# A change to a kernel

A Trainium2 kernel in raw Bass. Each change is traced through the code before it is run; then its result is given, and at the end why.

## The inputs

From the reference program:

~~~python
D_MODEL = 2048
BATCH = 1
SEQ = 256
DEPTH = 1
DIFF_HEADS = 8
DIFF_D = 64
NSA_HEADS = 8
NSA_KV = 2
NSA_GROUP = NSA_HEADS // NSA_KV
NSA_DK = 128
NSA_DV = 128
CMP_LEN = 32
CMP_STRIDE = 16
CMP_HIDDEN = 256
SLC_LEN = 64
SLC_TOPK = 16
WINDOW = 512
N_BUCKETS = 32
MAX_DISTANCE = 128
D_FF = 5632
CONV_W = 3
Q_BLOCK = 128
EPS = 1e-6
NEG = -1e30
FORCE = 1e30
TINY = 1e-30
DIFF_QK = DIFF_HEADS * 2 * DIFF_D
DIFF_V = DIFF_HEADS * 2 * DIFF_D
NSA_Q = NSA_HEADS * NSA_DK
NSA_K = NSA_KV * NSA_DK
NSA_V = NSA_KV * NSA_DV
N_GATES = NSA_HEADS * 3
SPLIT_SIZES = (DIFF_QK, DIFF_QK, DIFF_V, NSA_Q, NSA_K, NSA_V, NSA_K, NSA_V, NSA_K, NSA_V, N_GATES)
IN_COLS = 2 * DIFF_QK + DIFF_V + NSA_Q + 3 * (NSA_K + NSA_V) + N_GATES
MIX_WIDTH = DIFF_HEADS * 2 * DIFF_D + NSA_HEADS * NSA_DV
ATTN_WIDTH = D_MODEL // 2
HEAD_DIM = 64
N_Q_HEADS = ATTN_WIDTH // HEAD_DIM
N_KV_HEADS = 2
GROUP = N_Q_HEADS // N_KV_HEADS
KV_WIDTH = N_KV_HEADS * HEAD_DIM
WINDOW_2 = 128
BLOCK = 128
def setup_inputs(seed=0):
    out = dict(first_inputs(seed))
    for name, value in second_inputs(seed + 1).items():
        if name != "x":
            out[name + "_2"] = value
    return out
def setup_inputs(seed=0):
    import zlib
    import numpy as np
    out = dict(_drawn_inputs(seed))
    spreads = {}
    factors = {'lambda_q2': 8.0,
     'cmp_pos_k': 8.0,
     'conv_b': 5.884,
     'rnn_lb_logits_2': 8.0,
     'rnn_norm_gain_2': 3.908}
    for name, (base, spread) in spreads.items():
        noise = np.random.default_rng([zlib.crc32(name.encode()), seed]).standard_normal(out[name].shape)
        drawn = base * np.exp(spread * noise) if base else spread * noise
        out[name] = __import__('jax').numpy.asarray(drawn.astype(out[name].dtype))
    for name, factor in factors.items():
        out[name] = (out[name] * factor).astype(out[name].dtype)
    return out
~~~

## The kernel

This version passes the check below. Parts that the changes do not touch are left out, as marked.

~~~python
import math
import numpy as np
import concourse.bass as bass
from concourse import mybir
from contextlib import ExitStack
F32 = mybir.dt.float32
F32R = mybir.dt.float32r
I32 = mybir.dt.int32
ALU = mybir.AluOpType
ACT = mybir.ActivationFunctionType
AX = mybir.AxisListType
P = 128
D = 2048
S = 256
TT = S // P
KC = D // P
# ... lines 17 to 20 left out
HN = 8
NKV = 2
GATES = HN * 3
NB_BUCKETS = 32
CMP_LEN, CMP_STRIDE, HID = 32, 16, 256
NC = (S - CMP_LEN) // CMP_STRIDE + 1
# ... lines 27 to 38 left out
WIDE = 64
# ... lines 40 to 43 left out
NW = 512
TC = TILE // NW
# ... lines 46 to 51 left out
IN2_BLOCKS += [("tok", C_IR, NW), ("tok", C_IR + NW, NW), ("tok", C_GR, NW), ("tok", C_GR + NW, NW)]
IN2_FIRST = [sum(8 if kind == "tok" else 4 for kind, _, _ in IN2_BLOCKS[:k]) for k in range(len(IN2_BLOCKS))]
IN2_TILES = 88
FEAT_NO = {k: sum(b[0] == "feat" for b in IN2_BLOCKS[:k]) for k in range(len(IN2_BLOCKS)) if IN2_BLOCKS[k][0] == "feat"}
TOK_NO = {k: sum(b[0] == "tok" for b in IN2_BLOCKS[:k]) for k in range(len(IN2_BLOCKS)) if IN2_BLOCKS[k][0] == "tok"}
IN2_BANKS = [(2 * (k % 2), 2 * (k % 2) + 1) for k in range(14)] + [(0, 2), (3, 0), (2, 3)]
WINDOW_AT = {24 + 3 * s // 2: s for s in range(HA)}
LEVEL_AT = {60 + 2 * e: e for e in range(8)}
VALUES_AT = 76
MIX2_BANK = (0, 1, 6, 7, 4, 5, 2, 3)
IN1_BLOCKS = [("feat", C_KC, 256), ("feat", C_VC, 256), ("feat", C_KS, 256), ("feat", C_KW, 256),
              ("tok", C_VS, 256), ("feat", C_NQ, 256), ("tok", C_VW, 256 + GATES)]
IN1_BLOCKS += [("feat", C_NQ + 256 * i, 256) for i in range(1, 4)] + [("tok", C_DV, NW)]
for _i in range(4):
    IN1_BLOCKS += [("feat", C_DQ + 256 * _i, 256), ("feat", C_DK + 256 * _i, 256)]
IN1_BLOCKS += [("tok", C_DV + NW, NW)]
IN1_FIRST = [sum(8 if kind == "tok" else 4 for kind, _, _ in IN1_BLOCKS[:k]) for k in range(len(IN1_BLOCKS))]
IN1_TILES = 96
REGION1_TILES = IN1_TILES + 32
IN1_FEAT = {k: sum(b[0] == "feat" for b in IN1_BLOCKS[:k]) for k in range(len(IN1_BLOCKS)) if IN1_BLOCKS[k][0] == "feat"}
IN1_TOK = {k: sum(b[0] == "tok" for b in IN1_BLOCKS[:k]) for k in range(len(IN1_BLOCKS)) if IN1_BLOCKS[k][0] == "tok"}
BRANCH_AT = {34 + 2 * r: r for r in range(2 * HN)}
DIFF_AT = {70: 0, 73: 1, 76: 2, 79: 3, 82: 4, 85: 5, 90: 6, 93: 7}
DIFF_TURN = {76: 0, 79: 1, 82: 2, 84: 3, 87: 4, 90: 5, 95: 6, 98: 7}
DIFF_WEIGHED = {n + (6 if r < 3 else 5): r for n, r in DIFF_AT.items()}
DIFF_OUT = {79: (0,), 82: (1,), 85: (2,), 86: (3,), 98: (4, 5), 101: (6, 7)}
DIFF_SQUARES = {n + (4 if n < 87 else 3): heads for n, heads in DIFF_OUT.items()}
DIFF_PLACE = [(7, 0)] * 5 + [(7, 256), (4, 0), (4, 256)]
CMP_AT = {16: (0, 1), 20: (2, 3), 25: (4, 5), 29: (6, 7), 34: (8, 9), 38: (10, 11), 42: (12, 13), 46: (14, 15)}
CMP_OUT = {66: 0, 68: 1, 70: 2, 72: 3, 73: 4, 74: 5, 75: 6, 76: 7}
SLOTS_AT = {92: 0, 93: 1, 94: 2, 95: 3}
DIFF_BANK = (4, 5, 6, 7)
NORMED = {"out1": 0, "down1b": 1, "out2": 2, "down2b": 3}
HELD = 4
PIECES = 6
LAST = slice(3 * NW, 4 * NW)
LAST_BANK = {"out1": 6, "down1b": 6, "out2": 2, "down2b": 6}
TURN_BANK = {"n2": (2, 3, 4, 5, 6, 7, 2, 3), "n3": (2, 3, 4, 5, 6, 7, 2, 3), "n4": (4, 5, 6, 7, 2, 3, 4, 5)}
FIRST = {"up1a": 4, "in2": 5, "up2a": 4}
def in1_block(n):
    k = max(k for k in range(len(IN1_BLOCKS)) if IN1_FIRST[k] <= n)
    return k, n - IN1_FIRST[k]
def out1_tile(n):
    m = n - IN1_TILES
    if m < 16:
        return [(0, q) for q in range(6)][m] if m < 6 else [(1, q) for q in range(6)][m - 6] if m < 12 else ((m - 12) // 2, 6 + m % 2)
    return m // 8, m % 8
OUT1_END = {109: 0, 111: 1, 119: 2}
def in2_block(n):
    k = max(k for k in range(len(IN2_BLOCKS)) if IN2_FIRST[k] <= n)
    return k, n - IN2_FIRST[k]
class Gemm:
    def __init__(self, kind, first, blocks, tiles, acc=0, turned=0):
        self.kind, self.first, self.blocks, self.tiles, self.acc = kind, first, blocks, tiles, acc
        self.turned = turned
def plan():
    out, n, acc, up = {}, 0, 0, 0
# ... lines 109 to 112 left out
    for name, kind, blocks, tiles in order:
# ... lines 114 to 126 left out
def shape_constants():
# ... lines 128 to 142 left out
    ends = np.zeros((P, TT, NC), np.float32)
    for t in range(TT):
        for n in range(NC):
# ... lines 146 to 152 left out
    for n, ln in enumerate(LEVELS[:5]):
# ... lines 154 to 158 left out
def build(nc, w, out, scratch, roots):
# ... lines 160 to 162 left out
    def ev(name):
        if name not in sems:
            sems[name] = ctx.enter_context(nc.semaphore(name))
        return sems[name]
    with ctx:
# ... lines 168 to 185 left out
        vc4 = sb("vc4", [P, NKV, P])
# ... lines 187 to 195 left out
        KCV = sb("KCV", [P, 4, S], F32, mixer1)
# ... lines 197 to 200 left out
        branch_out = sb("branch_out", [P, HN, S], F32, mixer1)
# ... lines 202 to 204 left out
        keepc = sb("keepc", [P, 2, TT, NC], F32, mixer1)
# ... lines 206 to 222 left out
        pcT = KCV[:, 0:2, :]
# ... lines 224 to 234 left out
        sig_g = sb("sig_g", [P, TT, NW], F32, mixer2)
# ... lines 236 to 252 left out
        def spans_of(e, first=0, heads=HR):
            n = (HR * S) >> e
            at = slice(n // HR * first, n // HR * (first + heads))
# ... lines 256 to 261 left out
        both = ExitStack()
# ... lines 263 to 269 left out
        PS = ctx.enter_context(nc.psum_tensor("PS", [P, 8, 512], F32))
# ... lines 271 to 275 left out
        GAIN = {"n1": 0, "n2": 16, "n3": 32, "n4": 48, "attn": 64, "subln": 72, "rnn": 73, "one": 74}
        C_LB = 76
        def gain_of(turn, c):
            if turn == "mix1":
                at = GAIN["subln"] if c < HD else GAIN["one"]
            elif turn == "mix2":
                at = GAIN["attn"] + c if c < 8 else GAIN["rnn"]
            else:
                at = GAIN[turn] + c
            return cols[:, at:at + 1]
        def src_of(turn, t, c):
            if turn == "mix1":
                return DV[:, t, c * P:(c + 1) * P]
            if turn == "mix2":
# ... lines 290 to 297 left out
        def width(name, b):
            return NW
        def used(n):
            return n + SPLITS
        def tok_order(eng, name, tile, take, before, defer, extra, ahead, beside=None):
# ... lines 303 to 333 left out
        def place(name, i, b):
            if i is None:
                return b * NW, b, b % 2, width(name, b)
            return i * (2 * NW) + b * NW, i * 2 + b, b, NW
        def span(start, size):
            return slice(start, start + size) if isinstance(start, int) else bass.ds(start, size)
# ... lines 340 to 364 left out
        def in1_tok_dst(k):
            return (VS[:, :, :], VWG[:, :, :], DV[:, :, 0:NW], DV[:, :, NW:2 * NW])[IN1_TOK[k]]
# ... lines 367 to 377 left out
        def tok_dst(k):
            return (KV[:, :, :], IR[:, :, 0:NW], IR[:, :, NW:2 * NW], GR[:, :, 0:NW], GR[:, :, NW:2 * NW])[TOK_NO[k]]
        block = ctx.enter_context(nc.Block())
        @block.sync
        def _(sp):
# ... lines 383 to 414 left out
            for n in range(REGION1_TILES):
# ... lines 416 to 420 left out
                else:
                    b, q = out1_tile(n)
                    chunks, wd, row = TC, NW, (TC * q + 8) % KC
                    src = w["w_out"][0][row * P:(row + TC) * P, b * NW:(b + 1) * NW]
# ... lines 425 to 442 left out
            for k in range(PIECES):
                sp.wait_ge(ev("resid"), 3 * PIECES + k + 1)
                t, at = (0, slice(1024 * k, 1024 * k + 1024)) if k < 2 else (1, slice(512 * (k - 2), 512 * (k - 1)))
# ... lines 446 to 448 left out
        def _(pool):
# ... lines 450 to 458 left out
            for j, nm in enumerate(("lambda_q1", "lambda_q2", "lambda_k1", "lambda_k2")):
# ... lines 460 to 498 left out
            pool.memset(blocks[:, :, :, :, NC:NC + 1].rearrange("p v l g c -> p (v l g) c"), 0.0).then_inc(ev("blocks_done"), 1)
            for v in range(2):
                pool.wait_ge(ev("in1_rooted"), v + 1)
                for g in range(NKV):
                    for a in range(2):
                        src = KCV[:, 2 * v + g, 16 * a:16 * a + 16 * NC].rearrange("p (c b) -> p b c", b=16)
                        add = posT[:, v, 16 * a:16 * a + 16].rearrange("p (b o) -> p b o", o=1).broadcast_to((P, 16, NC))
                        pool.tensor_tensor(blocks[:, v, 16 * a:16 * a + 16, g, 0:NC], src, add, ALU.add).then_inc(ev("blocks_done"), 1)
            pool.wait_ge(ev("blocks_done"), 9)
            for j, nm in enumerate(("cmp_k_w2", "cmp_v_w2")):
# ... lines 509 to 549 left out
        def _(act):
# ... lines 551 to 568 left out
            def passage(name, nxt, turn, nth):
# ... lines 570 to 576 left out
                split_turned(turn, range(0, 8), TURN_BANK[turn])
                if nxt == "in2":
                    first_tile(nxt, 4)
                split_turned(turn, range(8, KC), TURN_BANK[turn])
                squares_of_x(nth, (1,))
            def tok(name, dst, before=None, defer=False, beside=None):
                g = G[name]
                junk = PS[:, 4 * (1 - g.turned):4 * (1 - g.turned) + 4, :]
                def tile(i, b, j, n):
                    s = b * g.tiles + j
                    wd = TC * (width(name, b) if i is None else NW)
# ... lines 588 to 591 left out
                def take(i, b):
# ... lines 593 to 604 left out
                    for t in range(TT):
                        last = nc.scalar.activation(dst[:, t, span(col, wd)], PS[:, 4 * g.turned + 2 * bank + t, 0:wd], ACT.Copy)
# ... lines 607 to 612 left out
            def squares_of_x(n, pieces):
                for k in pieces:
# ... lines 615 to 617 left out
                    half_ = slice(at * 1024, (at + 1) * 1024)
# ... lines 619 to 626 left out
            def split_turned(turn, chunks=range(KC), banks=range(8)):
                for c in chunks:
                    act.wait_ge(ev("turned_" + turn), c // 2 + 1)
                    nc.scalar.activation(actT[:, c, 0:S], PS[:, banks[c // 2], (c % 2) * S:(c % 2 + 1) * S], ACT.Copy,
                                         scale=gain_of(turn, c)).then_inc(ev("acthi_" + turn), 1)
            def feat(name, conv, before=None, beside=None):
# ... lines 633 to 641 left out
                def low_sums(i, s):
                    act.wait_ge(ev("tile_used"), used(i * FT + (g.first + FT)))
                    nc.scalar.activation(lowsum, PS[:, 4 * (s ^ g.turned):4 * (s ^ g.turned) + 4, S:2 * S], ACT.Copy).then_inc(ev("low_out"), 1)
# ... lines 645 to 696 left out
            split_turned("n1", range(8))
            for j in range(AHEAD):
                act.wait_ge(ev(f"landed{j}"), 16)
                nc.scalar.activation(whi[:, j, :], stage[:, j, :], ACT.Copy).then_inc(ev("hi_done"), 1)
                if j < 2:
                    split_turned("n1", range(8 + 4 * j, 12 + 4 * j))
# ... lines 703 to 714 left out
            def branch_exp(r):
                act.wait_ge(ev("branch_max"), r + 1)
                for q, (lo, hi) in enumerate(((0, P), (P, SK))):
# ... lines 718 to 725 left out
            def branches_out(h):
                act.wait_ge(ev("branch_pv_mm"), 2 * h + 2)
                nc.scalar.activation(branch_out[:, h, :], PS[:, 6, 0:S], ACT.Copy).then_inc(ev("branch_o"), 1)
            def diff_exp(r):
                act.wait_ge(ev("diff_max"), r + 1)
                for m in range(2):
                    for q, (lo, hi) in enumerate(((0, P), (P, SK))):
# ... lines 733 to 759 left out
            def compressed_exp():
                act.wait_ge(ev("cmp_shift"), 1)
                some = pcs[:, :, :, :].rearrange("p t h c -> p (t h) c")[:, :, 0:NC]
                nc.scalar.activation(some, some, ACT.Exp).then_inc(ev("cmp_exp"), 1)
            def compressed_turned(k):
                act.wait_ge(ev("pc_mm"), k + 1)
                nc.scalar.activation(pcT[:, k, :], PS[:, 7, S:2 * S], ACT.Copy).then_inc(ev("pc_out"), 1)
            def branch_high(i):
                act.wait_ge(ev("tile_used"), used(IN1_FIRST[-1] + i + 1))
                for h in (2 * i, 2 * i + 1):
                    act.wait_ge(ev("branch_sum"), h + 1)
                    nc.scalar.activation(actT[:, h, 0:S], branch_out[:, h, :], ACT.Copy).then_inc(ev("acthi_mix1"), 1)
# ... lines 772 to 777 left out
            def out1_squares(b, end):
# ... lines 779 to 781 left out
                for t in range(TT):
                    last = nc.scalar.activation(work[:, t * NW:(t + 1) * NW], PS[:, 2 * (b % 2) + 4 * (b // 2) + t, :], ACT.Square,
# ... lines 784 to 832 left out
            passage("out1", "up1a", "n2", 1)
# ... lines 834 to 837 left out
            passage("down1b", "in2", "n3", 2)
# ... lines 839 to 852 left out
            def sigmoids(g):
# ... lines 854 to 856 left out
                hs = slice(4 * g, 4 * g + 4)
# ... lines 858 to 860 left out
            def gate_sigmoid(g):
# ... lines 862 to 866 left out
                nc.scalar.activation(sig_g[:, :, :], GR[:, :, g * NW:(g + 1) * NW], ACT.Sigmoid).then_inc(ev("sig_g"), 1)
            def window_exp(s):
                act.wait_ge(ev("max2"), s + 1)
                for q, (lo, hi) in enumerate(((0, P), (P, SK))):
# ... lines 871 to 884 left out
            def blocks_out():
                act.wait_ge(ev("level_out"), 5)
                for q in range(P // NARROW):
                    at = slice(q * NARROW, (q + 1) * NARROW)
# ... lines 889 to 913 left out
            for n in range(FIRST["in2"], IN2_TILES + AHEAD):
# ... lines 915 to 941 left out
                if n in (89, 90):
                    split_turned("mix2", range(6 * (n - 89), 6 * (n - 88)), MIX2_BANK)
# ... lines 944 to 949 left out
            def last_chunks(j):
                if j == 2:
                    split_turned("mix2", range(12, KC), MIX2_BANK)
            tok("out2", "squares", beside=last_chunks)
            passage("out2", "up2a", "n4", 3)
# ... lines 955 to 961 left out
        def _(dve):
# ... lines 963 to 967 left out
            def tok(name, add, before=None, extra=None, beside=None):
                g = G[name]
                def tile(i, b, j, n):
                    s = b * g.tiles + j
                    wd = TC * (width(name, b) if i is None else NW)
# ... lines 973 to 975 left out
                def take(i, b):
                    col, nb, bank, wd = place(name, i, b)
                    if add:
                        dve.wait_ge(ev("tile_used"), used((nb + 1) * g.tiles + g.first))
                        for t in range(TT):
                            last = nc.vector.tensor_tensor(yacc[:, t, span(col, wd)], PS[:, 4 * g.turned + 2 * bank + t, 0:wd],
# ... lines 982 to 991 left out
            def feat(name, conv, before=None, beside=None):
# ... lines 993 to 1001 left out
                def join(i, s):
                    dve.wait_ge(ev("low_out"), i + (g.acc + 1))
                    to = pre[:, :, 2:2 + S] if conv else lowsum
                    nc.vector.tensor_tensor(to, PS[:, 4 * (s ^ g.turned):4 * (s ^ g.turned) + 4, 0:S], lowsum, ALU.add).then_inc(ev("pre_done"), 1)
# ... lines 1006 to 1077 left out
            def split_turned(turn, chunks=range(KC), banks=range(8)):
                for c in chunks:
                    dve.wait_ge(ev("acthi_" + turn), c // 2 * 2 + 2)
                    nc.vector.scalar_tensor_tensor(actT[:, c, S:2 * S], PS[:, banks[c // 2], (c % 2) * S:(c % 2 + 1) * S],
                                                   gain_of(turn, c), actT[:, c, 0:S].bitcast(F32),
                                                   ALU.mult, ALU.subtract).then_inc(ev("actlo_" + turn), 1)
# ... lines 1084 to 1096 left out
                    if nxt is not None:
                        first_tile(nxt, 1)
                dve.wait_ge(ev("part"), 5 * n + 4 + t)
                nc.vector.scalar_tensor_tensor(small[:, 2 + t:3 + t], parts[:, t, 3:4], 1.0 / D, small[:, 22 + t:23 + t],
                                               ALU.mult, ALU.add).then_inc(ev("var"), 1)
                weighed = nc.vector.tensor_tensor(yacc[:, t, LAST], yacc[:, t, LAST] if add else psum, grow[:, LAST], ALU.mult)
                if add:
                    me(weighed)
                else:
                    weighed.then_inc(ev("acc_free"), 1)
                    dve.wait_ge(ev("acc_free"), g.acc + 6 + t)
                if add and nxt is not None:
                    first_tile(nxt, 2)
                dve.wait_ge(ev("rstd"), {0: 4, 1: 7, 2: 13, 3: 16}[n] + t)
            def residual(name, t, at):
                nc.vector.scalar_tensor_tensor(x[:, t, at], yacc[:, t, at], small[:, 4 + t:5 + t], x[:, t, at],
                                               ALU.mult, ALU.add).then_inc(ev("resid"), 1)
            def passage(name, add, nxt, turn):
                dve.wait_ge(ev("grow_in"), 16 * (NORMED[name] + 1))
                first_parts(name)
                last_part(name, add, 0)
                residual(name, 0, slice(0, 1024))
                first_tile(nxt, 0)
                if not add:
                    first_tile(nxt, 1)
                residual(name, 0, slice(1024, D))
                last_part(name, add, 1, nxt)
                for q in range(3):
                    residual(name, 1, slice(q * NW, (q + 1) * NW))
                split_turned(turn, range(0, 8), TURN_BANK[turn])
                residual(name, 1, LAST)
                if nxt == "in2":
                    first_tile(nxt, 3)
                    split_turned(turn, range(8, 12), TURN_BANK[turn])
                    first_tile(nxt, 4)
                else:
                    first_tile(nxt, 2)
                    split_turned(turn, range(8, 12), TURN_BANK[turn])
                    first_tile(nxt, 3)
                split_turned(turn, range(12, KC), TURN_BANK[turn])
            def me(ins):
                then(dve, "dve", ins)
            def nothing():
                pass
            dve.sem_inc(ev("lo_done"), STAGES)
            dve.sem_inc(ev("acc_free"), 2)
            dve.sem_inc(ev("pre_done"), 2)
            dve.sem_inc(ev("g_lo"), 1)
            dve.wait_ge(ev("urow_mm"), 1)
            nc.vector.memset(urow[:, S:SK], NEG).then_inc(ev("urow"), 1)
            nc.vector.tensor_copy(urow[:, 0:S], PS[0:16, 5, 0:S]).then_inc(ev("urow"), 1)
            dve.wait_ge(ev("vecs_mm"), 1)
            me(nc.vector.tensor_copy(cols[:, 0:74], PS[:, 7, 0:74]))
            me(nc.vector.tensor_scalar(cols[:, 72:73], cols[:, 72:73], 1.0 - LAM_INIT, None, ALU.mult))
            nc.vector.memset(cols[:, 74:75], 1.0).then_inc(ev("gains"), 1)
            split_turned("n1", range(8))
            for j in range(AHEAD):
                dve.wait_ge(ev("hi_done"), j + 1)
                nc.vector.tensor_tensor(wlo[:, j, :], stage[:, j, :], whi[:, j, :].bitcast(F32), ALU.subtract).then_inc(ev("lo_done"), 1)
                if j < 2:
                    split_turned("n1", range(8 + 4 * j, 12 + 4 * j))
# ... lines 1158 to 1195 left out
            flat_p = pcs[:, :, :, :].rearrange("p t h c -> p (t h) c")[:, :, 0:NC]
# ... lines 1197 to 1236 left out
            def diff_weigh(r):
# ... lines 1238 to 1243 left out
                for q, (lo, hi) in enumerate(((0, P), (P, SK))):
                    last = nc.vector.tensor_scalar(probs[:, lo:hi], scores[:, 0, lo:hi], st[:, 8 + q:9 + q], None, ALU.mult)
                me(last)
                for q, (lo, hi) in enumerate(((0, P), (P, SK))):
# ... lines 1248 to 1268 left out
            def wide(k):
                return flat_c[:, k, :].rearrange("p (n o) -> p n o", o=1).broadcast_to((P, HN * TT, NC))
            def masked(src, k, op):
                for t in range(TT):
                    mask = keepc[:, k, t, :].rearrange("p (o c) -> p o c", o=1).broadcast_to((P, HN, NC))
                    last = nc.vector.tensor_tensor(pcs[:, t, :, 0:NC], src[:, t, :, 0:NC], mask, op)
                me(last)
            def compressed_taken():
                dve.wait_ge(ev("kc_mm"), 1)
                nc.vector.tensor_copy(kcT[:, :], PS[:, 7, 0:32])
                nc.vector.tensor_copy(vc4[:, :, :].rearrange("p g d -> p (g d)"), PS[:, 7, S:2 * S]).then_inc(ev("kc_out"), 1)
            def logits_taken():
                dve.wait_ge(ev("cmp_mm"), 1)
                nc.vector.tensor_copy(logitsT.rearrange("p k t q -> p (k t q)"), PS[:, 7, :]).then_inc(ev("logits_out"), 1)
            def compressed_scores():
                dve.wait_ge(ev("keep_in"), 48)
                dve.wait_ge(ev("constants_set"), 3)
                dve.wait_ge(ev("logits_mm"), 1)
                raw = PS[:, 7, :].rearrange("p (t h c) -> p t h c", h=HN, t=TT)
                for t in range(TT):
                    mask = keepc[:, 0, t, :].rearrange("p (o c) -> p o c", o=1).broadcast_to((P, 4, NC))
                    for g in range(NKV):
                        last = nc.vector.scalar_tensor_tensor(pcs[:, t, 4 * g:4 * g + 4, 0:NC],
                                                              raw[:, t, 4 * g:4 * g + 4, 16 * g:16 * g + NC],
                                                              small[:, 4 + t:5 + t], mask, ALU.mult, ALU.mult)
                me(last)
                masked(pcs, 1, ALU.add)
                me(nc.vector.tensor_reduce(flat_c[:, 0, :], flat_p, AX.X, ALU.max))
                nc.vector.tensor_tensor(flat_p, flat_p, wide(0), ALU.subtract).then_inc(ev("cmp_shift"), 1)
            def compressed_probs():
                dve.wait_ge(ev("cmp_exp"), 1)
                masked(pcs, 0, ALU.mult)
                me(nc.vector.tensor_reduce(flat_c[:, 1, :], flat_p, AX.X, ALU.add))
                me(nc.vector.tensor_scalar(flat_c[:, 1, :], flat_c[:, 1, :], TINY, None, ALU.max))
                me(nc.vector.reciprocal(flat_c[:, 1, :], flat_c[:, 1, :]))
                me(nc.vector.tensor_tensor(cst[:, 2, :, :], cst[:, 1, :, :], gate[:, :, :, 0], ALU.mult))
                nc.vector.tensor_tensor(flat_p, flat_p, wide(2), ALU.mult).then_inc(ev("cmp_probs"), 1)
            def compressed_added(h):
                dve.wait_ge(ev("cmp_o_mm"), h + 1)
                dve.wait_ge(ev("branch_o"), h + 1)
                nc.vector.tensor_tensor(branch_out[:, h, :], PS[:, 7, S:2 * S], branch_out[:, h, :], ALU.add).then_inc(ev("branch_sum"), 1)
            def branch_low(i):
                dve.wait_ge(ev("acthi_mix1"), 2 * i + 2)
                for h in (2 * i, 2 * i + 1):
                    nc.vector.tensor_tensor(actT[:, h, S:2 * S], branch_out[:, h, :], actT[:, h, 0:S].bitcast(F32), ALU.subtract)\
                        .then_inc(ev("actlo_mix1"), 1)
            def out1_weighed(b):
                dve.wait_ge(ev("grow_in"), 16)
                dve.wait_ge(ev("part"), b + 1)
                for t in range(TT):
                    last = nc.vector.tensor_tensor(yacc[:, t, b * NW:(b + 1) * NW], PS[:, 2 * (b % 2) + 4 * (b // 2) + t, :],
                                                   grow[:, b * NW:(b + 1) * NW], ALU.mult)
                last.then_inc(ev("acc_free"), 1)
            for n in range(AHEAD, REGION1_TILES):
                wd = region1_width(n)
                dve.wait_ge(ev("hi_done"), n + 1)
                nc.vector.tensor_tensor(wlo[:, n % SPLITS, 0:wd], stage[:, n % STAGES, 0:wd],
                                        whi[:, n % SPLITS, 0:wd].bitcast(F32), ALU.subtract).then_inc(ev("lo_done"), 1)
                if n - 3 in CMP_OUT:
                    compressed_added(CMP_OUT[n - 3])
                for r in DIFF_OUT.get(n - 3, ()):
                    diff_take(r)
                if n in (109, 110):
                    diff_low(n - 107)
                if n in (99, 100):
                    diff_low(n - 99)
                if n in DIFF_WEIGHED:
                    diff_weigh(DIFF_WEIGHED[n])
# ... lines 1337 to 1379 left out
            passage("out1", False, "up1a", "n2")
# ... lines 1381 to 1386 left out
            passage("down1b", True, "in2", "n3")
# ... lines 1388 to 1405 left out
            def forgets(g):
                hs = slice(4 * g, 4 * g + 4)
# ... lines 1408 to 1415 left out
            def keys(g):
                hs = slice(4 * g, 4 * g + 4)
# ... lines 1418 to 1485 left out
            def gate_silu(g):
                gr = GR[:, :, g * NW:(g + 1) * NW]
# ... lines 1488 to 1497 left out
            for n in range(FIRST["in2"], IN2_TILES + AHEAD):
# ... lines 1499 to 1542 left out
                if n in (89, 90):
                    split_turned("mix2", range(6 * (n - 89), 6 * (n - 88)), MIX2_BANK)
# ... lines 1545 to 1548 left out
            def last_chunks(j):
                if j == 2:
                    split_turned("mix2", range(12, KC), MIX2_BANK)
            gated(1)
            tok("out2", False, beside=last_chunks)
            passage("out2", False, "up2a", "n4")
# ... lines 1555 to 1560 left out
            for t in range(TT):
                last_part("down2b", True, t)
                for at in (slice(0, 1024), slice(1024, 2048)) if t == 0 else [slice(512 * q, 512 * q + 512) for q in range(4)]:
                    residual("down2b", t, at)
        @block.tensor
        def _(pe):
            def chunk(o, lhs, k, s, c, t, ends):
                h, l = whi[:, s, c * NW:(c + 1) * NW], wlo[:, s, c * NW:(c + 1) * NW]
# ... lines 1569 to 1576 left out
                        if t == 0:
                            pe.wait_ge(ev("lo_done"), base + (j + 1 + STAGES))
                        for c in range(TC):
                            last = chunk(PS[:, LAST_BANK[name] + t, :], lhs, TC * j + c, (base + j) % SPLITS, c, t, j == T - 1)
                        if t == 1:
                            last.then_inc(ev("tile_used"), 1)
                    if t == 0:
                        last.then_inc(ev("half_tile"), 1)
            def turn_chunks(turn, cs, t=0):
                for c in cs:
                    o = PS[:, TURN_BANK[turn][c // 2], c % 2 * S:c % 2 * S + S]
                    at = slice(c * P, (c + 1) * P)
                    last = nc.tensor.transpose(o[:, t * P:(t + 1) * P], x[:, t, at], ident[:, :])
                    if t == 1 and c % 2:
                        last.then_inc(ev("turned_" + turn), 1)
            def passage(name, turn):
                n = NORMED[name]
                pe.wait_ge(ev("resid"), PIECES * n + 2)
                turn_chunks(turn, range(0, 10))
                if name == "down1b":
                    for _ in range(2):
                        turn_chunks(turn, range(0, 10))
                pe.wait_ge(ev("resid"), PIECES * n + 3)
                turn_chunks(turn, range(0, 4), t=1)
                turn_chunks(turn, range(10, 12))
                pe.wait_ge(ev("resid"), PIECES * n + 4)
                turn_chunks(turn, range(4, 8), t=1)
                pe.wait_ge(ev("resid"), PIECES * n + 5)
                turn_chunks(turn, range(8, 12), t=1)
            def last_chunks(turn):
                n = {"n2": 0, "n3": 1, "n4": 2}[turn]
                pe.wait_ge(ev("actlo_" + turn), 4)
                turn_chunks(turn, range(12, KC))
                pe.wait_ge(ev("resid"), PIECES * n + 6)
                turn_chunks(turn, range(12, KC), t=1)
            def tok(name, lhs, up=None, turned=None, extra=None, between=None):
                g, pairs = G[name], PAIRS[name]
                T = g.tiles
                def one(i, b, base):
                    _, nb, bank, wd = place(name, i, b)
                    pe.wait_ge(ev("acc_free"), nb + (g.acc + 1))
                    ends = name in NORMED and i is None and b == g.blocks - 1
                    for j in range(T - HELD if ends else T):
                        if between is not None and b == 0:
                            between(j)
                        if turned is not None and b == 0:
                            pe.wait_ge(ev("actlo_" + turned), max(4, TC * (j + 1)))
                        if up is not None and b == 0 and j == T - (2 if up.startswith("up2") else 1):
                            pe.wait_ge(ev("g_lo"), 1 + G[up].acc + G[up].blocks)
                        s = (b * T + j) % SPLITS
                        pe.wait_ge(ev("lo_done"), base + (j + 1 + STAGES))
                        for c in range(TC):
                            for t in range(TT):
                                last = chunk(PS[:, 4 * g.turned + 2 * bank + t, 0:wd], lhs, TC * j + c, s, c, t, j == T - 1)
# ... lines 1631 to 1635 left out
                    pe.wait_ge(ev("g_lo"), G[up].acc + G[up].blocks)
                if between is not None:
                    pairs = 0
                elif name in NORMED and pairs:
                    pairs -= 1
                if pairs:
                    with pe.Fori(0, pairs) as i:
                        for b in range(2):
                            one(i, b, i * (2 * T) + (g.first + b * T))
                for b in range(2 * pairs, g.blocks):
                    if extra is not None:
                        extra(b)
                    one(None, b, g.first + b * T)
            def feat(name, down=None, turned=None):
                g = G[name]
                def one(i, s):
                    new = turned is not None and isinstance(i, int) and i == 0
                    pe.wait_ge(ev("pre_done"), i + (g.acc + 1))
                    if s == 1 and down is not None:
                        pe.wait_ge(ev("acc_free"), 2 + G[down].acc + G[down].blocks)
                    for j in range(FT):
                        if new and j == 1:
                            last_chunks(turned)
                        pe.wait_ge(ev("lo_done"), i * FT + (g.first + j + 1 + STAGES))
                        for c in range(FC):
                            k = j % (FT // 2) * FC + c
                            if new and j < FT // 2:
                                pe.wait_ge(ev("actlo_" + turned), k + 1)
                            for f in range(2):
                                o = PS[:, 4 * (s ^ g.turned) + 2 * (j // (FT // 2)) + f, :]
                                at = slice(c * FW + f * P, c * FW + (f + 1) * P)
                                nc.tensor.matmul(o, whi[:, j % SPLITS, at], actT[:, k, :], start=k == 0, stop=False)
                            for f in range(2):
                                o = PS[:, 4 * (s ^ g.turned) + 2 * (j // (FT // 2)) + f, :]
                                at = slice(c * FW + f * P, c * FW + (f + 1) * P)
                                last = nc.tensor.matmul(o[:, S:2 * S], wlo[:, j % SPLITS, at], actT[:, k, 0:S],
                                                        start=False, stop=k == KC - 1)
                        last.then_inc(ev("tile_used"), 1)
                if turned is not None:
                    one(0, 0)
                    one(1, 1)
                with pe.Fori(1 if turned is not None else 0, g.blocks // 2) as r:
                    for s in range(2):
                        one(r * 2 + s, s)
            def turn(name, ready, n):
                for c in range(KC):
                    if name == "n1" and c == 10:
                        pe.wait_ge(ev("urow"), 2)
                    if name == "n1" and c == 14:
                        pe.wait_ge(ev("gains"), 1)
                    for t in range(TT):
                        at = (c % 2) * S + t * P
# ... lines 1688 to 1697 left out
            turn("n1", "x_in", 32)
# ... lines 1699 to 1712 left out
            def in1_tile(n):
# ... lines 1714 to 1724 left out
                if kind == "feat":
                    for c in range(FC):
                        at_k = FC * j + c
                        for f in range(2):
                            o, at = PS[:, bank + f, :], slice(c * FW + f * P, c * FW + (f + 1) * P)
                            nc.tensor.matmul(o, whi[:, s, at], actT[:, at_k, :], start=at_k == 0, stop=False)
                        for f in range(2):
                            o, at = PS[:, bank + f, :], slice(c * FW + f * P, c * FW + (f + 1) * P)
# ... lines 1733 to 1747 left out
            def out1_here(n):
# ... lines 1749 to 1762 left out
                tok_tile(2 * (b % 2) + 4 * (b // 2), n % SPLITS, NW, TC * q).then_inc(ev("tile_used"), 1)
# ... lines 1764 to 1786 left out
                for i in range(4):
                    for g in range(NKV):
                        for a in range(2):
                            last = nc.tensor.matmul(PS[32 * i:32 * i + 16, 7, S + g * P:S + (g + 1) * P],
                                                    hid[:, 1, a, g * 16:g * 16 + 16], w2[:, 1, a, :], start=a == 0, stop=a == 1)
                last.then_inc(ev("kc_mm"), 1)
            def compressed_logits():
                pe.wait_ge(ev("kc_out"), 1)
                for g in range(NKV):
                    for i in range(4):
                        last = nc.tensor.matmul(PS[32 * i:32 * i + 32, 7, g * S:(g + 1) * S], kcT[:, :], NQ[:, 4 * g + i, :],
                                                start=True, stop=True)
                last.then_inc(ev("cmp_mm"), 1)
            def logits_turn():
                pe.wait_ge(ev("logits_out"), 1)
                for t in range(TT):
                    for g in range(NKV):
                        last = nc.tensor.transpose(PS[:, 7, t * S + g * P:t * S + (g + 1) * P], logitsT[:, g, t, :], ident[:, :])
                last.then_inc(ev("logits_mm"), 1)
            def compressed_turn(k):
                pe.wait_ge(ev("cmp_probs"), 1)
                if k:
                    pe.wait_ge(ev("pc_out"), k)
                for t in range(TT):
                    last = nc.tensor.transpose(PS[:, 7, S + t * P:S + (t + 1) * P],
                                               pcs[:, t, 4 * k:4 * k + 4, :].rearrange("p h c -> p (h c)"), ident[:, :])
                last.then_inc(ev("pc_mm"), 1)
            def compressed_values(h):
                pe.wait_ge(ev("pc_out"), 2)
                if h:
                    pe.wait_ge(ev("branch_sum"), h)
                rows = slice(32 * (h % 4), 32 * (h % 4) + NC)
                nc.tensor.matmul(PS[:, 7, S:2 * S], vc4[rows, h // 4, :], pcT[rows, h // 4, :], start=True, stop=True)\
                    .then_inc(ev("cmp_o_mm"), 1)
            def branch_scores(r):
                h, kind = r // 2, r % 2
                pe.wait_ge(ev("in1_join"), 5 + h // 2)
                pe.wait_ge(ev("in1_rooted"), 3 + kind)
                if r >= 1:
                    pe.wait_ge(ev("branch_max"), r)
                q, k, o = NQ[:, h, :], KSW[:, 2 * kind + h // (HN // NKV), :], PS[:, 4, :]
                nc.tensor.matmul(o[:, 0:P], q[:, 0:P], k[:, 0:P], start=True, stop=True)
                nc.tensor.matmul(o[:, P:SK], q[:, P:S], k[:, 0:S], start=True, stop=True).then_inc(ev("branch_log_mm"), 1)
            def branch_turn(r):
                pe.wait_ge(ev("branch_probs"), r + 1)
                if r >= 1:
                    pe.wait_ge(ev("branch_pt_out"), r)
                for b in range(3):
                    last = nc.tensor.transpose(PS[:, 5, b * P:(b + 1) * P], scores[:, r % 2, b * P:(b + 1) * P], ident[:, :])
                last.then_inc(ev("branch_pt_mm"), 1)
            def branch_values(r):
                h, kind = r // 2, r % 2
                pe.wait_ge(ev("branch_pt_out"), r + 1)
                if r == 0:
                    pe.wait_ge(ev("in1_tok"), 4)
                if kind == 0 and h >= 1:
                    pe.wait_ge(ev("branch_o"), h)
                at = h // (HN // NKV) * P
                v, pt = [(VS, VWG)[kind][:, t, at:at + P] for t in range(TT)], probsT[:, r % 2, :]
                nc.tensor.matmul(PS[:, 6, 0:S], v[0], pt[:, 0:S], start=kind == 0, stop=False)
                nc.tensor.matmul(PS[:, 6, P:S], v[1], pt[:, S:SK], start=False, stop=kind == 1)\
                    .then_inc(ev("branch_pv_mm"), 1)
            def diff_scores(r):
# ... lines 1850 to 1855 left out
                for first, end, keys in ((0, P, P), (P, S, S)):
                    for m in range(2):
                        rows = slice(64 * m, 64 * m + 64)
                        last = nc.tensor.matmul(PS[:, 4 + m, first:first + keys], DQK[rows, 0, r, first:end],
                                                DQK[rows, 1, r, 0:keys], start=True, stop=True)
                last.then_inc(ev("diff_log_mm"), 1)
            def diff_turn(r):
                pe.wait_ge(ev("diff_probs"), r + 1)
                if r == 0:
                    pe.wait_ge(ev("branch_o"), HN)
# ... lines 1866 to 1870 left out
            def diff_values(r):
                pe.wait_ge(ev("diff_pt_out"), r + 1)
                pe.wait_ge(ev("in1_tok"), 6 if r < 4 else 8)
                if r == 0:
                    pe.wait_ge(ev("branch_sum"), HN)
# ... lines 1876 to 1898 left out
            for n in range(REGION1_TILES - HELD):
# ... lines 1900 to 1927 left out
                if n in CMP_OUT:
                    compressed_values(CMP_OUT[n])
                if n in (95, 105):
                    diff_chunks(n // 105)
                if n < IN1_TILES:
                    in1_tile(n)
                else:
                    out1_here(n)
            held_tiles("out1", actT, REGION1_TILES - 8)
            passage("out1", "n2")
            feat("up1a", turned="n2")
            tok("down1a", gT1, "up1a")
            feat("up1b", "down1a")
            tok("down1b", gT1, "up1b")
            passage("down1b", "n3")
            def in2_tile(n):
                k, j = in2_block(n)
                kind, _, wd = IN2_BLOCKS[k]
                banks, s = IN2_BANKS[k], n % SPLITS
                if j == 0 and k == 14:
                    pe.wait_ge(ev("in2_join"), FEAT_NO[12] + 1)
                elif j == 0 and k > 14:
                    pe.wait_ge(ev("in2_tok"), 2 * TOK_NO[k - 2] + 2)
                elif k < 14 and j == 0 and k >= 2:
                    if k - 2 in FEAT_NO:
                        pe.wait_ge(ev("in2_join"), FEAT_NO[k - 2] + 1)
                    else:
                        pe.wait_ge(ev("in2_tok"), 2 * TOK_NO[k - 2] + 2)
                if k == 0 and j == 2:
                    last_chunks("n3")
                if k == 0:
                    pe.wait_ge(ev("actlo_n3"), TC * (j + 1))
                pe.wait_ge(ev("lo_done"), G["in2"].first + n + 1 + STAGES)
                if kind == "feat":
                    for c in range(FC):
                        at_k = FC * j + c
                        for f in range(2):
                            o, at = PS[:, banks[f], :], slice(c * FW + f * P, c * FW + (f + 1) * P)
                            nc.tensor.matmul(o, whi[:, s, at], actT[:, at_k, :], start=at_k == 0, stop=False)
                        for f in range(2):
                            o, at = PS[:, banks[f], :], slice(c * FW + f * P, c * FW + (f + 1) * P)
                            last = nc.tensor.matmul(o[:, S:2 * S], wlo[:, s, at], actT[:, at_k, 0:S], start=False, stop=at_k == KC - 1)
                else:
                    for t in range(TT):
                        if t == 1 and j == 0 and k >= 14:
                            pe.wait_ge(ev("in2_tok"), 2 * TOK_NO[k - 1] + 1)
                        for c in range(TC):
                            at_k = TC * j + c
                            h, l = whi[:, s, c * wd:(c + 1) * wd], wlo[:, s, c * wd:(c + 1) * wd]
                            o = PS[:, banks[t], 0:wd]
                            ah, al = actT[:, at_k, t * P:(t + 1) * P], actT[:, at_k, S + t * P:S + (t + 1) * P]
                            nc.tensor.matmul(o, ah, h, start=at_k == 0, stop=False)
                            nc.tensor.matmul(o, ah, l, start=False, stop=False)
                            last = nc.tensor.matmul(o, al, h, start=False, stop=at_k == KC - 1)
                        if t == 0 and j == 7 and k >= 13:
# ... lines 1983 to 1992 left out
            def window_pair(p):
# ... lines 1994 to 1998 left out
                for first, last, keys in ((0, P, P), (P, S, S)):
                    for u in range(2):
                        rows = slice(64 * u, 64 * u + 64)
                        done = nc.tensor.matmul(PS[:, 4 + 2 * u, first:first + keys], QAT[rows, p, first:last],
                                                KD[rows, 2 * p // (HA // NKV), 0:keys], start=True, stop=True)
# ... lines 2004 to 2013 left out
            def window_values(p):
                pe.wait_ge(ev("pt_out2"), 2 * p + 2)
                v = P + 2 * p // (HA // NKV) * 64
                for u in range(2):
                    for q, b, rows in ((0, 0, 0), (1, 1, 0), (1, 2, 1)):
                        for half in range(2):
                            last = nc.tensor.matmul(PS[64 * half:64 * half + 64, 5 + 2 * u, SK + 64 * q:SK + 64 * q + 64],
                                                    probsT2[:, u, b * P + 64 * half:b * P + 64 * half + 64], KV[:, rows, v:v + 64],
                                                    start=rows == 0, stop=b != 1)
                    last.then_inc(ev("pv_mm2"), 1)
            def level(e):
# ... lines 2025 to 2033 left out
                if e == 0:
                    for r in range(HR * TT):
                        for q in range(P // NARROW):
                            at = slice(r % TT * P + q * NARROW, r % TT * P + (q + 1) * NARROW)
# ... lines 2038 to 2050 left out
                elif e == 6:
                    for r in range(HR * TT):
                        h, at = r // TT, r % TT * P
                        rows = slice(r % TT * WIDE, (r % TT + 1) * WIDE)
                        last = nc.tensor.matmul(PS[rows, 7, h * WIDE:(h + 1) * WIDE], key[:, h, at:at + WIDE],
# ... lines 2056 to 2062 left out
            def square(bank, keys, queries):
                for r in range(HR * TT):
                    for q in range(P // NARROW):
                        at = slice(r % TT * P + q * NARROW, r % TT * P + (q + 1) * NARROW)
# ... lines 2067 to 2069 left out
            def values(g):
# ... lines 2071 to 2074 left out
                for r in range(8 * g, 8 * g + 8):
                    h, t = r // TT, r % TT
                    v, o = slice(h * P, (h + 1) * P), PS[:, 6 - 2 * g + r % 8 // 4, r % 4 * P:(r % 4 + 1) * P]
# ... lines 2078 to 2115 left out
            tok("out2", actT, turned="mix2", between=last_turned)
            passage("out2", "n4")
            feat("up2a", turned="n4")
# ... lines 2119 to 2144 left out
~~~

## The check

Each version is built for the chip and then run in the instruction-level simulator with its race detector on. The run must end, and the outputs must be finite and agree with the reference within bounds. A version can fail by a data race, a semaphore race, a deadlock, NaN or inf, wrong values, a read of memory that it has not written, or a refusal by the build. The simulator fills memory that was never written with NaN and refuses most reads of bytes that still belong to an earlier tile. The race detector takes semaphore waits and drains, with what follows from them, as order. Queue order serves between TensorE's matmuls and transposes, except in the row-tile case below; on another engine it does not order a compute instruction's write after an earlier compute instruction's read, whatever the distance. It also counts as data races, when nothing orders them, two engines on one PSUM bank and 32-partition quadrant, reads included; two matmuls from different row tiles of one tiling mode into one bank and quadrant; and two Pool instructions in which different Q7 cores both read or both write the same 16 partitions, the cores being counted from each operand's start partition. A wait on an engine's compute instruction covers its earlier compute instructions. Most reads of SBUF or PSUM bytes last written under another tensor's name are refused, padding included.

## Change 1, to the kernel above

~~~diff
--- before.py
+++ after.py
@@ -78,7 +78,7 @@
 DIFF_SQUARES = {n + (4 if n < 87 else 3): heads for n, heads in DIFF_OUT.items()}
 DIFF_PLACE = [(7, 0)] * 5 + [(7, 256), (4, 0), (4, 256)]
 CMP_AT = {16: (0, 1), 20: (2, 3), 25: (4, 5), 29: (6, 7), 34: (8, 9), 38: (10, 11), 42: (12, 13), 46: (14, 15)}
-CMP_OUT = {66: 0, 68: 1, 70: 2, 72: 3, 73: 4, 74: 5, 75: 6, 76: 7}
+CMP_OUT = {66: 0, 69: 1, 72: 2, 75: 3}
 SLOTS_AT = {92: 0, 93: 1, 94: 2, 95: 3}
 DIFF_BANK = (4, 5, 6, 7)
 NORMED = {"out1": 0, "down1b": 1, "out2": 2, "down2b": 3}
@@ -1303,10 +1303,12 @@
                 me(nc.vector.reciprocal(flat_c[:, 1, :], flat_c[:, 1, :]))
                 me(nc.vector.tensor_tensor(cst[:, 2, :, :], cst[:, 1, :, :], gate[:, :, :, 0], ALU.mult))
                 nc.vector.tensor_tensor(flat_p, flat_p, wide(2), ALU.mult).then_inc(ev("cmp_probs"), 1)
-            def compressed_added(h):
-                dve.wait_ge(ev("cmp_o_mm"), h + 1)
-                dve.wait_ge(ev("branch_o"), h + 1)
-                nc.vector.tensor_tensor(branch_out[:, h, :], PS[:, 7, S:2 * S], branch_out[:, h, :], ALU.add).then_inc(ev("branch_sum"), 1)
+            def compressed_added(p):
+                dve.wait_ge(ev("cmp_o_mm"), 2 * p + 2)
+                for u, h in enumerate((2 * p, 2 * p + 1)):
+                    dve.wait_ge(ev("branch_o"), h + 1)
+                    nc.vector.tensor_tensor(branch_out[:, h, :], PS[:, 7, u * S:(u + 1) * S], branch_out[:, h, :], ALU.add)\
+                        .then_inc(ev("branch_sum"), 1)
             def branch_low(i):
                 dve.wait_ge(ev("acthi_mix1"), 2 * i + 2)
                 for h in (2 * i, 2 * i + 1):
@@ -1811,13 +1813,14 @@
                     last = nc.tensor.transpose(PS[:, 7, S + t * P:S + (t + 1) * P],
                                                pcs[:, t, 4 * k:4 * k + 4, :].rearrange("p h c -> p (h c)"), ident[:, :])
                 last.then_inc(ev("pc_mm"), 1)
-            def compressed_values(h):
+            def compressed_values(p):
                 pe.wait_ge(ev("pc_out"), 2)
-                if h:
-                    pe.wait_ge(ev("branch_sum"), h)
-                rows = slice(32 * (h % 4), 32 * (h % 4) + NC)
-                nc.tensor.matmul(PS[:, 7, S:2 * S], vc4[rows, h // 4, :], pcT[rows, h // 4, :], start=True, stop=True)\
-                    .then_inc(ev("cmp_o_mm"), 1)
+                if p:
+                    pe.wait_ge(ev("branch_sum"), 2 * p)
+                for u, h in enumerate((2 * p, 2 * p + 1)):
+                    rows = slice(32 * (h % 4), 32 * (h % 4) + NC)
+                    nc.tensor.matmul(PS[:, 7, u * S:(u + 1) * S], vc4[rows, h // 4, :], pcT[rows, h // 4, :], start=True, stop=True)\
+                        .then_inc(ev("cmp_o_mm"), 1)
             def branch_scores(r):
                 h, kind = r // 2, r % 2
                 pe.wait_ge(ev("in1_join"), 5 + h // 2)
~~~

### Trace

1. The diff, hunk by hunk.
- Hunk 1: `CMP_OUT` goes from eight entries (one head each) to `{66: 0, 69: 1, 72: 2, 75: 3}`, one pair each. It sets the tile numbers at which TensorE calls `compressed_values` (n) and VectorE calls `compressed_added` (n + 3).
- Hunk 2: `compressed_added(p)` waits `cmp_o_mm` >= 2p + 2, then per head waits `branch_o` >= h + 1 and adds `PS[:, 7, u * S:(u + 1) * S]` into `branch_out[:, h, :]`, incrementing `branch_sum`. Columns 0:256 of bank 7 are newly read here.
- Hunk 3: `compressed_values(p)` waits `pc_out` >= 2 and `branch_sum` >= 2p, then issues two matmuls into the two halves of bank 7, with operands `vc4[rows, h // 4, :]` and `pcT[rows, h // 4, :]`, each incrementing `cmp_o_mm`.

2. The TensorE loop with numbers. NC = (256 - 32) // 16 + 1 = 15, S = 256.
- p = 0, n = 66: h = 0 has rows 0:15 and writes columns 0:256; h = 1 has rows 32:47 and writes columns 256:512. `cmp_o_mm` reaches 2.
- p = 1, n = 69: waits `branch_sum` >= 2; h = 2 has rows 64:79, h = 3 has rows 96:111; group 0. `cmp_o_mm` reaches 4.
- p = 2, n = 72: waits 4; rows 0:15 and 32:47 of group 1. Reaches 6.
- p = 3, n = 75: waits 6; rows 64:79 and 96:111 of group 1. Reaches 8.
Each output is `PS[:, 7, ...]`: all 128 partitions, because `vc4[rows, g, :]` has 128 columns. All four quadrants of bank 7 are written by every one of these matmuls.

3. Operands. `vc4` and `pcT` (an alias of `KCV[:, 0:2, :]`) are in SBUF, both sliced at the same `rows`, starting at 0, 32, 64 or 96. The output is 256 fp32 columns, half a bank. `vc4` is written in `compressed_taken`, `pcT[:, k, :]` in `compressed_turned`, and `pe.wait_ge(ev("pc_out"), 2)` covers both k. VectorE's add has one PSUM input and one SBUF input. Nothing here is illegal, and no tensor is added.

4. Does the second `start=True` spoil the first half? The Trainium skill, page "PSUM — Partial Sum Buffer", states that the first-matmul flag clears the written-bits of the whole bank on the quadrants written, and leaves the data. Head 2p is a complete group (`start=True, stop=True`), and no later matmul accumulates onto its result in columns 0:256. The values of head 2p survive for VectorE to read.

5. Semaphore counts on VectorE. The call fires when `n - 3 in CMP_OUT`: n = 69, 72, 75, 78. The waits on `cmp_o_mm` are 2, 4, 6, 8, all given by TensorE alone, and matmuls complete in program order. `branch_sum` reaches 2, 4, 6, 8, from VectorE alone. Its other waiters are `branch_high` (h + 1, at most 8) and `diff_values(0)` (`HN` = 8). The totals of both semaphores are still 8, so every wait is met by one definite increment.

6. Does VectorE read bank 7 while TensorE writes it? The wait on 2p + 2 comes before both adds, so both matmuls of the pair are finished. The next pair waits `branch_sum` >= 2p, which the second add of pair p - 1 increments; a wait on an engine's compute instruction covers its earlier compute instructions. Both directions between these two engines are closed by those two lines.

7. Earlier users of columns 0:256 of bank 7. `compressed_scores` views the whole bank as `raw` and reads parts of it, then follows the chain `cmp_shift`, `cmp_exp`, `cmp_probs`, `pc_mm`, `pc_out`. TensorE waits `pc_out` >= 2 before the first pair, which orders it after those reads and after ScalarE's copy of `PS[:, 7, S:2 * S]`. Other users of bank 7 near n = 66 to 75 would be in left-out lines and are not judged.

8. Later users. `DIFF_PLACE` puts heads 0 to 4 at (7, 0), the columns that are now also used here. `diff_values` opens with `if r == 0: pe.wait_ge(ev("branch_sum"), HN)`, so its first write follows all eight adds. That wait keeps the new half safe from the diff writes.

9. Deadlock? `compressed_added(p)` at VectorE step n + 3 needs TensorE at step n, which needs `lo_done` only for tiles before n. TensorE at n = 69 waits `branch_sum` >= 2, given at VectorE step 69, after the `wlo` write of tile 69. That write needs `hi_done` 70, which depends on `SPLITS` and `STAGES`, whose definitions are left out. The passing code has a tighter case: TensorE at n = 73 (h = 4) waited `branch_sum` >= 4, given at VectorE step 75, two tiles ahead. The new case needs VectorE zero tiles ahead, so any slack that served two serves zero. The last add moves from step 79 to 78, earlier for `diff_values(0)`. `branch_o` >= 8 is now needed at step 78 and >= 2 at step 69; `BRANCH_AT` ends at n = 64, and the lag of `branches_out` behind it is in left-out lines. No cycle shows in the printed lines.

10. Neighbours on TensorE: the two matmuls of one pair. They are issued back to back in `for u, h in enumerate((2 * p, 2 * p + 1))` with no wait between them; `.then_inc(ev("cmp_o_mm"), 1)` increments, but TensorE never waits on `cmp_o_mm`. The Trainium skill, page "TensorE: Matmul & The Clock Gate", states that the row of the tile position comes from the start partition of `lhsT` and `rhs`, and that small-K matmuls in distinct row groups run concurrently. For p = 0 the starts are 0 and 32, with K = 15 in both: two different row tiles of the same tiling mode. Both write bank 7 on all four quadrants (step 2).

11. Do disjoint columns help? The Trainium skill, page "PSUM — Partial Sum Buffer", states that different row tiles cannot access one bank at the same time, that software has to synchronise them, and that guarding goes by bank and quadrant, not by address. The check counts two matmuls from different row tiles of one tiling mode into one bank and quadrant, when nothing orders them, as a data race, and queue order does not serve across such row tiles. Before the change, `pe.wait_ge(ev("branch_sum"), h)` stood between consecutive heads and ordered them through `cmp_o_mm` and VectorE's add. That wait now stands only between pairs. The passing row-tiled pairs differ: `diff_scores` uses banks `4 + m` and `window_pair` banks `4 + 2 * u`, one bank per row tile. The head 0 and head 1 matmuls at n = 66 are unordered in one bank.

12. Weighing. The counts balance, the operands are legal, the start flags keep the data, and no cycle appears in the printed lines. One fault holds on every schedule: the two matmuls of each pair, from row tiles 0 and 32 (or 64 and 96), write bank 7 with nothing but queue order between them. It is first met at p = 0, n = 66. The forecast is a data race reported on PSUM bank 7.

Verdict before the run: it fails with a data race (chance of passing: 4 in 100).

### Result

The version failed with a data race.

~~~text
PsumBankConflict: PSUM bank conflict (core 0): PE WRITE(PS) and the earlier PE WRITE(PS) both use PSUM bank 7, partitions 0-31, and nothing orders them: the earlier instruction is PE instruction #1210 and engine PE is only synchronized with PE instructions through #1170. PSUM collision: two Tensor Engine matmuls from different row tiles (stationary operands at SBUF partitions 0 and 32, tiling mode 32x128) write the same PSUM bank quadrant (partitions 0-127 and 0-127) without ordering. The PE array runs different row tiles of one tiling mode concurrently; on trn2 this is NRT error 1004 (PSUM_COLLISION) at 4 or more fp32 columns per matmul and silently wrong sums at 1-2 columns.
Prior Instruction I-9989 :  PE Matmult wait:S[pc_out]>=2 out=[dt.float32@PS_set+3584:[[4096, 128], [1, 256]]] in=[dt.float32@KCV_set:[[1024, 15], [1, 256]], dt.float32@vc4_set:[[256, 15], [1, 128]]] start_tensor_calc=True stop_tensor_calc=True tile_size=(32, 128) tile_position=(0, 0)  update:S[cmp_o_mm]++1
Current Instruction I-9990 :  PE Matmult out=[dt.float32@PS_set+3840:[[4096, 128], [1, 256]]] in=[dt.float32@KCV_set+32768:[[1024, 15], [1, 256]], dt.float32@vc4_set+8192:[[256, 15], [1, 128]]] start_tensor_calc=True stop_tensor_calc=True tile_size=(32, 128) tile_position=(32, 0)  update:S[cmp_o_mm]++1
~~~

## Trying a fix

Steps 10 and 11 found it. I-9989 is head 0, tile position (0, 0), and I-9990 is head 1, position (32, 0). Both write bank 7 on partitions 0-127. The second carries no wait, and TensorE is synchronized only through #1170, short of #1210.

~~~diff
--- before.py
+++ after.py
@@ -1820,4 +1820,6 @@
                 for u, h in enumerate((2 * p, 2 * p + 1)):
                     rows = slice(32 * (h % 4), 32 * (h % 4) + NC)
+                    if u:
+                        pe.wait_ge(ev("cmp_o_mm"), h)
                     nc.tensor.matmul(PS[:, 7, u * S:(u + 1) * S], vc4[rows, h // 4, :], pcT[rows, h // 4, :], start=True, stop=True)\
                         .then_inc(ev("cmp_o_mm"), 1)
~~~

For h = 1, 3, 5, 7 the new wait counts exactly the increments of the earlier heads, so the first matmul of each pair completes before the second starts. TensorE's earlier matmuls supply that count, so no cycle arises, and the later increment follows the wait. Pairs, columns and totals stay. The remaining risk is a user of bank 7, columns 0:256, in left-out lines, or a tighter schedule there; neither looks likely. Chance of passing: 90 in 100.

The patched version passed the check.

The pass confirms the wait on `cmp_o_mm` in the order of all four pairs, with no deadlock and no clash over columns 0:256; the patched version was not run on a chip. It cures the fault and keeps the pairing, but gives up the overlap of the pair's row tiles. Pairing heads h and h + 4, which share a row tile, would be another place, untested, with the `branch_o` waits and `branch_sum` counts reworked.

## Why change 1 failed

The deciding rule is the one that step 11 cites: different row tiles cannot access one bank at once, and software must order them. Before the change, `pe.wait_ge(ev("branch_sum"), h)` stood before every head after the first and protected these matmuls.

A chip would meet the fault too: the page that step 11 names reports error 1004 for such writes at four or more fp32 columns, and these have 256.

The trace in hindsight. Steps 10 and 11 decided it, and they hold. Step 9 rested on left-out lines (`SPLITS`, `STAGES`, the lag of `branches_out`) and on a comparison with the passing code; step 7 left other users of bank 7 unjudged. The failing run stopped at p = 0. The patched version ran all four pairs to the end, so the check met neither a deadlock nor a conflict with another user of columns 0:256. The trace named no second fault, and none appeared.

To carry over. When a change batches small-K matmuls whose operands start at different partitions (0, 32, 64, 96), check that any two of them from different row tiles of one tiling mode either write different PSUM banks or quadrants or are still ordered by a semaphore wait that follows from the earlier one's completion or by an explicit drain; different columns of one bank and queue order are not enough.
